# A change to a kernel

A Trainium2 kernel in raw Bass. Each change is traced through the code before it is run; then its result is given, and at the end why.

## The inputs

From the reference program:

~~~python
D_MODEL = 1024
BATCH = 1
SEQ = 1024
DEPTH = 2
N_A_LAYERS = DEPTH // 2
N_B_LAYERS = DEPTH - N_A_LAYERS
HG_HEADS = 8
HG_DK = 128
HG_DV = D_MODEL // HG_HEADS
HG_KEY_WIDTH = HG_HEADS * HG_DK
HG_VAL_WIDTH = HG_HEADS * HG_DV
HG_CHUNK = 64
SWA_Q_HEADS = 16
SWA_KV_HEADS = 4
SWA_GROUP = SWA_Q_HEADS // SWA_KV_HEADS
SWA_HEAD_DIM = 64
SWA_WIDTH = SWA_Q_HEADS * SWA_HEAD_DIM
SWA_KV_WIDTH = SWA_KV_HEADS * SWA_HEAD_DIM
WINDOW = 128
SWA_BLOCK = WINDOW
MEM_TOKENS = 256
MEM_HEADS = 4
MEM_HEAD_DIM = 128
MEM_WIDTH = MEM_HEADS * MEM_HEAD_DIM
ROPE_THETA = 10000.0
NORM_EPS = 1e-6
A_IN_SPLITS = (HG_KEY_WIDTH, HG_KEY_WIDTH, HG_VAL_WIDTH, HG_VAL_WIDTH, MEM_WIDTH, MEM_WIDTH)
B_IN_SPLITS = (SWA_WIDTH, SWA_WIDTH, MEM_WIDTH, MEM_WIDTH)
A_IN_WIDTH = sum(A_IN_SPLITS)
B_IN_WIDTH = sum(B_IN_SPLITS)
A_OUT_WIDTH = HG_VAL_WIDTH + MEM_WIDTH
B_OUT_WIDTH = SWA_WIDTH + MEM_WIDTH
kernel_name = "yoco_hgrn2_swa_sink_memory_trunk"
_drawn_inputs = setup_inputs
def setup_inputs(seed: int = 0) -> dict:
    key = jax.random.key(seed)
    ks = jax.random.split(key, 20)
    def nrm(k, shape, scale):
        return jax.random.normal(k, shape, jnp.float32) * scale
    x = nrm(ks[0], (BATCH, SEQ, D_MODEL), 1.0)
    mem = nrm(ks[1], (BATCH, MEM_TOKENS, D_MODEL), 1.0)
    offsets = jax.random.randint(ks[2], (BATCH, 1), 0, 4096, dtype=jnp.int32)
    positions = offsets + jnp.arange(SEQ, dtype=jnp.int32)[None, :]
    return {
        "x": x,
        "mem": mem,
        "positions": positions,
        "pre_norm_g": 1.0 + nrm(ks[3], (DEPTH, D_MODEL), 0.02),
        "post_norm_g": 1.0 + nrm(ks[4], (DEPTH, D_MODEL), 0.02),
        "mem_norm_g": 1.0 + nrm(ks[5], (DEPTH, D_MODEL), 0.02),
        "w_mem_kv": nrm(ks[6], (DEPTH, D_MODEL, 2 * MEM_WIDTH), D_MODEL ** -0.5),
        "a_w_in": nrm(ks[7], (N_A_LAYERS, D_MODEL, A_IN_WIDTH), D_MODEL ** -0.5),
        "a_lb_logits": nrm(ks[8], (N_A_LAYERS + 1, HG_KEY_WIDTH), 0.5),
        "a_out_norm_g": 1.0 + nrm(ks[9], (N_A_LAYERS, HG_VAL_WIDTH), 0.02),
        "a_w_out": nrm(ks[10], (N_A_LAYERS, A_OUT_WIDTH, D_MODEL), A_OUT_WIDTH ** -0.5),
        "kv_norm_g": 1.0 + nrm(ks[11], (D_MODEL,), 0.02),
        "w_kv_shared": nrm(ks[12], (D_MODEL, 2 * SWA_KV_WIDTH), D_MODEL ** -0.5),
        "b_w_in": nrm(ks[13], (N_B_LAYERS, D_MODEL, B_IN_WIDTH), D_MODEL ** -0.5),
        "b_sinks": nrm(ks[14], (N_B_LAYERS, SWA_Q_HEADS), 0.5),
        "b_w_out": nrm(ks[15], (N_B_LAYERS, B_OUT_WIDTH, D_MODEL), B_OUT_WIDTH ** -0.5),
    }
def setup_inputs(seed=0):
    import zlib
    import numpy as np
    out = dict(_drawn_inputs(seed))
    spreads = {}
    factors = {'mem_norm_g': 7.435, 'a_out_norm_g': 10.677, 'kv_norm_g': 17.197, 'b_sinks': 48.527}
    for name, (base, spread) in spreads.items():
        noise = np.random.default_rng([zlib.crc32(name.encode()), seed]).standard_normal(out[name].shape)
        drawn = base * np.exp(spread * noise) if base else spread * noise
        out[name] = __import__('jax').numpy.asarray(drawn.astype(out[name].dtype))
    for name, factor in factors.items():
        out[name] = (out[name] * factor).astype(out[name].dtype)
    return out
~~~

## The kernel

This version passes the check below. Parts that the changes do not touch are left out, as marked.

~~~python
from contextlib import ExitStack
import numpy as np
import concourse.bass as bass
from concourse import mybir
F32 = mybir.dt.float32
F32R = mybir.dt.float32r
I32 = mybir.dt.int32
U8 = mybir.dt.uint8
ACT = mybir.ActivationFunctionType
ALU = mybir.AluOpType
AX = mybir.AxisListType
P = 128
D = 1024
T = 1024
KB = D // P
HALF = 512
HEADS = 8
CH = T // P
LEVELS = 7
MT = 256
MH = 4
EB = 12
GROUPS = 4
DH = 64
EPS = 1e-6
BIG = float(2.0 ** 62)
MEM_SCALE = float(P) ** -0.5
SWA_SCALE = float(DH) ** -0.5
NEG = -1e38
PI = float(np.pi)
N_H = 0
N_AM = N_H + 4 * HEADS
N_AO = N_AM + 4 * MH
N_K = N_AO + KB
N_S = N_K + 4
# ... lines 36 to 42 stand in the diff
        self.n = base + 4 * stage + i
        self.before = base // 2 + 2 * stage + i // 2
def wait(eng, semaphore, value):
    if not (isinstance(value, int) and value <= 0):
        eng.wait_ge(semaphore, value)
def build(nc, x, mem, positions, pre_g, post_g, mem_g, w_mem, a_w_in, lb_logits, out_g, a_w_out, kv_g,
          w_kv, b_w_in, sinks, b_w_out, c_ident, c_level, c_window, c_freq, h_dram, k_dram, out):
    ctx = ExitStack()
    with ctx:
        def sem(name):
            return ctx.enter_context(nc.semaphore(name))
        def psum(name, shape, dt=F32):
            return ctx.enter_context(nc.psum_tensor(name, shape, dt))
        place = [-(-nc.sbuf_base // 64) * 64]
        def sb(name, shape, dt=F32, at=None):
            size = int(np.prod(shape[1:])) * (1 if dt == U8 else 4)
            if at is None:
                at = place[0]
                place[0] += -(-size // 64) * 64
            return nc.alloc_sbuf_tensor_at(name, shape, dt, offset=at)
        X = sb("X", [P, 16, T], F32R)
        O = sb("O", [P, EB, T])
        w_raw = sb("w_raw", [P, 2, EB, P])
        w_hi = sb("w_hi", [P, 2, EB, P], F32R)
        w_lo = sb("w_lo", [P, 2, EB, P], F32R)
        ident = sb("ident", [P, P])
        ones = sb("ones", [P, P])
        r2_at = place[0]
        level_mask = sb("level_mask", [P, LEVELS, HALF], U8)
        ST = sb("ST", [P, 2, P])
        R2 = sb("R2", [P, T], at=r2_at)
        assert r2_at + 4 * T <= place[0]
# ... lines 75 to 87 left out
        EL = sb("EL", [P, CH])
# ... lines 89 to 95 left out
        ROW = 4 * T
        def ar(name, row, shape, dt=F32):
            return sb(name, shape, dt, at=arena + int(row * ROW))
        CUM = ar("CUM", 0, [P, T])
        KK = ar("KK", 1, [P, T])
        Q = ar("Q", 2, [P, 2, T])
        E2 = ar("E2", 4, [P, 2, T])
        KH = ar("KH", 6, [P, 2, T])
        QH = ar("QH", 8, [P, 2, HALF])
        PT = ar("PT", 9, [P, T])
        TV = ar("TV", 10, [P, T])
        SQ = ar("SQ", 11, [P, HALF])
        RN = ar("RN", 11.5, [P, HALF])
        XS = E2
        RB0 = PT
        MHI = ar("MHI", 0, [P, KB, MT], F32R)
        MLO = ar("MLO", 2, [P, KB, MT], F32R)
        MP = ar("MP", 4, [P, 2, 2, MT])
        PTM = ar("PTM", 5, [P, 2, T])
        MS = [ar("MS0", 5, [P, KB, MT]), ar("MS1", 4, [P, KB, MT])]
        MSQ = [ar("MSQ0", 8, [P, 2, MT]), ar("MSQ1", 9.5, [P, 2, MT])]
        MQ = ar("MQ", 7, [P, T])
        MT1 = ar("MT1", 8, [P, T])
        KM = ar("KM", 9, [P, MT])
        TVM = ar("TVM", 9.25, [P, MT])
        VM = ar("VM", 9.5, [P, 2, P])
        RBM = [q[:, 0, :] for q in MSQ]
        ROPE_AT = 10
        rope_c = ar("rope_c", ROPE_AT, [P, T])
        rope_s = ar("rope_s", ROPE_AT + 1, [P, T])
        assert arena + (ROPE_AT + 2) * ROW <= nc.sbuf_usable_end, (arena, nc.sbuf_usable_end)
        OLO = ar("OLO", 0, [P, 8, T], F32R)
        HR = ar("HR", 0, [P, KB, T])
        RB = ar("RB", 8, [P, T])
        KST = ar("KST", 0, [P, 2, T])
        KP = ar("KP", 2, [P, 2, T])
        VALL = ar("VALL", 4, [P, CH, 2 * P])
        VG = ar("VG", 6, [P, CH, DH])
        QR = ar("QR", 6.5, [P, 2, T])
        PTS = ar("PTS", 8.5, [P, 2, 4, P])
        LMF = O[:, 8:12, :].rearrange("p a t -> p (a t)")[:, 0:LEVELS * HALF].rearrange("p (l t) -> p l t", l=LEVELS)
        T1 = O[:, 8, :]
        T2 = O[:, 9, :]
        VN = O[:, 10, :]
        KDT = O[:, 11, :]
        RA = O[:, 9, :]
# ... lines 142 to 148 stand in the diff
        MB = psum("MB", [P, HALF])
        SCF = SC[:, :, :].rearrange("p a t -> p (a t)")
        s_const = sem("s_const")
        s_x_in = [sem(f"s_x_in{e}") for e in range(KB)]
        s_memset = sem("s_memset")
        s_w_in = [sem("s_w_in0"), sem("s_w_in1")]
        s_w_scaled = sem("s_w_scaled")
        s_whi = sem("s_whi")
        s_wlo = sem("s_wlo")
        s_whi_x = sem("s_whi_x")
        s_wlo_x = sem("s_wlo_x")
        s_mm = sem("s_mm")
        s_lb = sem("s_lb")
        s_level = sem("s_level")
        s_lbd = sem("s_lbd")
        s_xsq = sem("s_xsq")
        s_xss = sem("s_xss")
        s_rb0 = sem("s_rb0")
        s_xs = sem("s_xs")
        s_xhi = sem("s_xhi")
        s_xlo = sem("s_xlo")
        s_h_out = [sem("s_h_out0"), sem("s_h_out1")]
        s_sg = sem("s_sg")
        s_clamp = sem("s_clamp")
        s_silu = sem("s_silu")
        s_k = sem("s_k")
        s_cum = sem("s_cum")
        s_tv = sem("s_tv")
        s_vT = sem("s_vT")
        s_vn = sem("s_vn")
# ... lines 179 to 269 left out
        s_spT = sem("s_spT")
# ... lines 271 to 284 left out
        def _(sp):
            for e in range(KB):
                sp.dma_start(O[:, e, :], x[:, e, :]).then_inc(s_x_in[e], 16)
            for dst, src in (
                (ident[:, :], c_ident), (window[:, :], c_window), (freq[:, :], c_freq),
# ... lines 290 to 333 left out
            def residual(layer, src, dst, stored):
# ... lines 335 to 337 left out
                for j in range(KB):
                    wait_row(sp, layer, j)
                    sp.dma_start(dst[:, j, :], O[:, j, :]).then_inc(stored[j % 2], 16)
# ... lines 341 to 343 left out
            with sp.Fori(0, GROUPS) as g:
                for i in range(4):
                    at = g * 2 + i % 2
                    load(Tile(N_S, g, i), part(b_w_in, at + KB if i < 2 else at))
# ... lines 348 to 355 left out
        def _(pe):
# ... lines 357 to 394 left out
            def hgrn_units(r):
                def v_turn(part):
                    def unit():
# ... lines 398 to 401 left out
                        for c in range(4):
                            at = (4 * part + c) * P
                            mm = nc.tensor.transpose(MB[:, c * P:(c + 1) * P], TV[:, at:at + P], ident[:, :])
# ... lines 405 to 418 left out
                def level(l):
                    def unit():
# ... lines 421 to 425 left out
                        for c in range(CH):
# ... lines 427 to 430 left out
                def kd_turn(part):
                    def unit():
# ... lines 433 to 437 left out
                        for c in range(4):
                            at = (4 * part + c) * P
                            mm = nc.tensor.transpose(MB[:, c * P:(c + 1) * P], E2[:, 0, at:at + P], ident[:, :])
                        mm.then_inc(s_kdT, 1)
                    return unit
                def chunk(c):
                    def unit():
# ... lines 445 to 454 left out
                        if c > 0:
                            pe.wait_ge(s_st, (CH - 1) * r + c)
# ... lines 457 to 460 left out
                        if c < CH - 1:
# ... lines 462 to 515 left out
            def mem_units(layer, m, last=False):
                r = MH * layer + m
                def v_turn():
                    pe.wait_ge(s_tvm, r + 1)
                    for a in range(2):
                        mm = nc.tensor.transpose(MB[:, a * P:(a + 1) * P], TVM[:, a * P:(a + 1) * P], ident[:, :])
                    mm.then_inc(s_vmT, 1)
                def scores(j):
                    def unit():
                        if j == 0:
                            pe.wait_ge(s_km, r + 1)
                            pe.wait_ge(s_mq, r + 1)
                        if j >= 2:
                            pe.wait_ge(s_mexp, 4 * r + j - 1)
                        for a in range(2):
                            at = (2 * j + a) * P
                            mm = nc.tensor.matmul(SC[:, j % 2, a * MT:(a + 1) * MT], MQ[:, at:at + P], KM[:, :],
                                                  start=True, stop=True)
                        mm.then_inc(s_msc, 1)
                    return unit
                def turn(j):
                    def unit():
# ... lines 538 to 542 left out
                        for b in range(2):
                            for a in range(2):
                                mm = nc.tensor.transpose(MB[:, (2 * b + a) * P:(2 * b + a + 1) * P],
                                                         MP[:, j % 2, a, b * P:(b + 1) * P], ident[:, :])
# ... lines 547 to 558 left out
                s, t, v = scores, turn, values
# ... lines 560 to 582 left out
            def out_phase(base, layer):
# ... lines 584 to 602 left out
                for half in range(2):
                    nc.tensor.matmul(SC[:, half, :], ones[:, :], O[:, 10, half * HALF:(half + 1) * HALF],
                                     start=True, stop=False)
                pe.wait_ge(s_ysq, KB * (layer + 1))
                for half in range(2):
                    mm = nc.tensor.matmul(SC[:, half, :], ones[:, :], O[:, 9, half * HALF:(half + 1) * HALF],
# ... lines 609 to 612 left out
            def row_ready(j):
# ... lines 614 to 616 left out
                for half in range(2):
                    mm = nc.tensor.matmul(SC[:, half, :], ones[:, :], O[:, 8 + j % 2, half * HALF:(half + 1) * HALF],
# ... lines 619 to 627 left out
            tile(Tile(N_K, 0, 3))
            for i in range(2):
                pe.wait_ge(s_tvs, i + 1)
                for part in range(2):
                    if i or part:
                        pe.wait_ge(s_vs, 2 * i + part)
                    for c in range(4):
                        at = (4 * part + c) * P
                        mm = nc.tensor.transpose(MB[:, c * P:(c + 1) * P], T1[:, at:at + P] if i == 0 else RA[:, at:at + P],
                                                 ident[:, :])
                    mm.then_inc(s_vsT, 1)
            def swa_units(r, begin=SWA_ROUNDS):
                def scores(b):
                    def unit():
                        if b == 0:
                            pe.wait_ge(s_kp, 16 * 4 * (r + 1))
                            pe.wait_ge(s_rot, 2 + 2 * r + 2)
                        for p in range(2):
                            if b:
                                pe.wait_ge(s_msk, 16 * r + 2 * b + p - 1)
                            lo = P if b == 0 else 0
                            sc = SC[:, p, :].rearrange("q (h k) -> q h k", h=2)
                            mm = nc.tensor.matmul(sc[:, :, lo:2 * P], QR[:, p, b * P:(b + 1) * P],
                                                  KP[:, :, (b - 1) * P + lo:(b + 1) * P], start=True, stop=True)
                            mm.then_inc(s_sc, 1)
                    return unit
                def turn(b, k):
                    def unit():
                        pe.wait_ge(s_spn, CH * r + b + 1)
                        if b:
# ... lines 658 to 664 stand in the diff
                    def unit():
                        pe.wait_ge(s_spt, 15 * r + 2 * b + 1)
                        if b == 0:
                            pe.wait_ge(s_vg, r + 1)
                        else:
                            pe.wait_ge(s_so, CH * r + b)
                        blocks = (1,) if b == 0 else (0, 1)
                        for odd in range(2):
                            for k in blocks:
                                heads = PTS[:, k, odd:4:2, :]
                                mm = nc.tensor.matmul(OB[odd * DH:(odd + 1) * DH, 0:2 * P],
                                                      VG[:, b - 1 + k, :], heads, start=(k == blocks[0]), stop=(k == 1))
                        mm.then_inc(s_spv, 1)
                    return unit
                steps = [{}, {}, {}, {}]
                def put(k, unit):
# ... lines 681 to 692 stand in the diff
            def swa_stage(g, units):
                tiles = [Tile(N_S, g, i) for i in range(4)]
                pe.wait_ge(s_rot, 2 + 2 * g - 1) if not (isinstance(g, int) and g == 0) else pe.wait_ge(s_tvs, 1)
                tile(tiles[0], units[0])
                pe.wait_ge(s_rot, 2 + 2 * g) if not (isinstance(g, int) and g == 0) else pe.wait_ge(s_tvs, 2)
                tile(tiles[1], units[1])
                pe.wait_ge(s_sgate, 2 * g + 1)
                tile(tiles[2], units[2])
                pe.wait_ge(s_sgate, 2 * g + 2)
                tile(tiles[3], units[3])
            swa_stage(0, (None,) * 4)
            with pe.Fori(1, GROUPS) as g:
                swa_stage(g, swa_units(g - 1))
            u = swa_units(GROUPS - 1, SWA_LAST_ROUNDS)
            pe.wait_ge(s_rot, 2 + 2 * GROUPS - 1)
            tile(Tile(N_BM, 0, 0), u[0])
            pe.wait_ge(s_rot, 2 + 2 * GROUPS)
            tile(Tile(N_BM, 0, 1), u[1])
            for e in range(KB):
                mem_sum(1, e)()
            alone(u[2:])
            mem_phase(N_BM, 1)
            out_phase(N_BO, 1)
        @block.scalar
        def _(act):
            A = nc.scalar.activation
            def w_high(t, scaled=None, rows=slice(0, KB), extra=False):
                act.wait_ge(s_w_in[t.slot], 16 * (t.before + 1))
                if scaled is not None:
                    act.wait_ge(s_w_scaled, scaled)
                wait(act, s_mm, t.n - 1)
                A(w_hi[:, t.slot, rows, :], w_raw[:, t.slot, rows, :], ACT.Copy).then_inc(s_whi_x if extra else s_whi, 1)
# ... lines 725 to 731 left out
            for e in range(KB):
# ... lines 733 to 735 left out
                A(KH[:, e % 2, :], O[:, e, :], ACT.Square).then_inc(s_xsq, 1)
            act.wait_ge(s_lbd, 1)
            A(lbt[:, :, :], lb2[:, :, :], ACT.Exp).then_inc(s_lb, 1)
            w_high(Tile(N_H, 0, 0))
# ... lines 740 to 747 left out
            def hgrn_steps(r):
# ... lines 749 to 760 left out
                def q_decay():
                    act.wait_ge(s_hat, LEVELS * r + 6)
                    A(E2[:, 1, :], CUM[:, :], ACT.Exp).then_inc(s_dec, 1)
                    A(EL[:, :], CUM[:, P - 1:T:P], ACT.Exp).then_inc(s_el, 1)
# ... lines 765 to 813 left out
            def head_stage(h, project, attend):
# ... lines 815 to 820 left out
                w_high(tiles[1])
# ... lines 822 to 828 left out
                w_high(tiles[2])
# ... lines 830 to 851 left out
                w_high(tiles[3])
# ... lines 853 to 864 left out
                if project:
                    w_high(Tile(N_H, h + 1, 0))
# ... lines 867 to 885 left out
            def mem_attend(layer, m):
# ... lines 887 to 890 left out
                def exps(j):
                    act.wait_ge(s_mneg, 4 * r + j + 1)
                    for a in range(2):
                        e = A(MP[:, j % 2, a, :], SC[:, j % 2, a * MT:(a + 1) * MT], ACT.Exp, scale=MEM_SCALE,
                              bias=sm_neg[:, j % 2, a:a + 1], accum_out=sm_den[:, j % 2, a:a + 1])
                    e.then_inc(s_mexp, 1)
# ... lines 897 to 899 left out
                return v_copy, exps, p_copy
            def mem_stage(base, layer, m, project, attend, gain, last=False):
                r = MH * layer + m
                if attend:
                    v_copy, exps, p_copy = mem_attend(layer, m - 1)
                    act.wait_ge(s_mm, Tile(base, m, 0).n)
                    A(TVM[:, :], Z[:, 1, 0:MT], ACT.Copy).then_inc(s_tvm, 1)
                if project and attend:
                    w_high(Tile(base, m, 1), 20 + 2 * m + 2 if gain else None)
                if attend:
                    v_copy()
                    exps(0)
                    exps(1)
                    p_copy(0)
                    exps(2)
                    p_copy(1)
                    exps(3)
                    p_copy(2)
                    p_copy(3)
                if project and attend:
                    w_high(Tile(base, m, 2))
# ... lines 921 to 925 left out
                if project:
                    if attend:
                        w_high(Tile(base, m, 3))
# ... lines 929 to 931 left out
                    if gain and not last:
                        w_high(Tile(base, m + 1, 0), 20 + 2 * m + 3)
                    else:
                        w_high(Tile(base, m + 1, 0))
# ... lines 936 to 945 left out
            def out_phase(base, layer):
                v_copy, exps, p_copy = mem_attend(layer, MH - 1)
                def split(*rows):
                    for e in rows:
                        A(X[:, e, :], O[:, e, :], ACT.Copy).then_inc(s_ohi, 1)
# ... lines 951 to 954 left out
                else:
                    act.wait_ge(s_so, CH * GROUPS)
                w_high(Tile(base, 0, 0), rows=slice(KB, EB), extra=True)
                v_copy()
                split(0, 1, 2)
                exps(0)
                exps(1)
# ... lines 962 to 964 left out
                exps(2)
                p_copy(1)
                split(5)
                exps(3)
# ... lines 969 to 973 left out
                def one(s, i, last=False):
                    t = Tile(base, s, i)
                    j = 4 * s + i
                    if not last:
                        w_high(Tile(base, s, i + 1) if i < 3 else Tile(base, s + 1, 0), rows=slice(0, EB))
                    elif layer == 0:
                        w_high(Tile(N_K, 0, 0), 1)
# ... lines 981 to 983 left out
                    A(O[:, 8 + i % 2, :], Z[:, i % 2, :], ACT.Square).then_inc(s_ysq, 1)
                    A(O[:, j, :], Z[:, i % 2, :], ACT.Copy, scale=post_col[:, layer, j:j + 1]).then_inc(s_y, 1)
# ... lines 986 to 989 left out
                    one(1, i, last=(i == 3))
                    if layer == 0 and i == 0:
                        act.wait_ge(s_rtg, 1)
                        A(rope_s[:, :], rope_s[:, :], ACT.Sin)
                        A(rope_c[:, :], rope_c[:, :], ACT.Sin).then_inc(s_rope, 1)
                        nc.scalar.preload_act_table_set("natural_log_exp_and_others")
                act.wait_ge(s_yss, layer + 1)
                A(RB[:, :], SCF, ACT.Ln, scale=1.0 / D, bias=eps_c[:, :])\
                    .then_inc(s_rbl, 1)
                act.wait_ge(s_rbl, layer + 1)
                A(RB[:, :], RB[:, :], ACT.Exp, scale=-0.5).then_inc(s_rb, 1)
            mem_phase(N_AM, 0)
            out_phase(N_AO, 0)
            w_high(Tile(N_K, 0, 1), 2)
            for j in range(KB):
                wait_row(act, 0, j)
                A(X[:, j, :], O[:, j, :], ACT.Copy).then_inc(s_xhi, 1)
                if j >= 2:
                    act.wait_ge(s_hss, j - 1)
                A(O[:, 8 + j % 2, :], O[:, j, :], ACT.Square).then_inc(s_hsq, 1)
            act.wait_ge(s_hss, KB)
            A(R2[:, :], SCF, ACT.Ln, scale=1.0 / D, bias=eps_c[:, :]).then_inc(s_rb2l, 1)
            act.wait_ge(s_rb2l, 1)
            A(R2[:, :], R2[:, :], ACT.Exp, scale=-0.5).then_inc(s_rb2, 1)
            w_high(Tile(N_K, 0, 2), 3)
            w_high(Tile(N_K, 0, 3), 4)
            w_high(Tile(N_S, 0, 0), 5)
            for i in range(2):
                for part in range(2):
                    act.wait_ge(s_vsT, 2 * i + part + 1)
                    A(VALL[:, 4 * part:4 * part + 4, i * P:(i + 1) * P], MB[:, :], ACT.Copy).then_inc(s_vs, 1)
# ... lines 1021 to 1027 stand in the diff
                          accum_out=sm_den[:, b % 2, h:h + 1])
                    A(sm_snk[:, b % 2, :], sm_snk[:, b % 2, :], ACT.Exp).then_inc(s_sexp, 1)
                def p_copy(b, k):
                    act.wait_ge(s_spT, 15 * r + (2 * b + k if b else 1))
                    if b:
                        act.wait_ge(s_spv, CH * r + b)
                    A(PTS[:, k, :, :], MB[:, :], ACT.Copy).then_inc(s_spt, 1)
                return exps, p_copy
            def swa_stage(g, project, attend):
                tiles = [Tile(N_S, g, i) for i in range(4)]
                if attend:
                    exps, p_copy = swa_attend(g - 1)
                def rounds(i0, i1):
                    for i in range(i0, i1):
                        copies(i)
                        if i < CH:
                            exps(i)
                def copies(i, halves=(0, 1)):
                    for k in halves:
                        if i > 2 or (i == 2 and k == 1):
                            p_copy(i - 2, k)
                def gate(i, step):
                    if step == 0:
                        act.wait_ge(s_zs, 2 * g + i + 1)
                        wait(act, s_sgate, 2 * g + i)
                        A(T1, Z[:, i, :], ACT.Exp, scale=-1.0).then_inc(s_ssg, 1)
                    else:
                        act.wait_ge(s_sclamp, 2 * g + i + 1)
                        A(T1, T1, ACT.Ln, bias=1.0).then_inc(s_ssg, 1)
                        act.wait_ge(s_ssg, 6 * g + 3 * i + 2)
                        A(T1, T1, ACT.Exp, scale=-1.0).then_inc(s_ssg, 1)
# ... lines 1059 to 1106 stand in the diff
                        act.wait_ge(s_vs, 4)
                    else:
                        act.wait_ge(s_spv, CH * g)
                    A(VG[:, :, :], VALL[:, :, bass.ds(g * DH, DH)], ACT.Copy).then_inc(s_vg, 1)
            swa_stage(0, True, False)
            with act.Fori(1, GROUPS) as g:
                swa_stage(g, True, True)
            swa_stage(GROUPS, False, True)
            mem_phase(N_BM, 1)
            out_phase(N_BO, 1)
        @block.vector
        def _(dve):
            TT = nc.vector.tensor_tensor
            STT = nc.vector.scalar_tensor_tensor
            TS = nc.vector.tensor_scalar
            def w_low(t, rows=slice(0, KB), extra=False):
                dve.wait_ge(s_whi_x if extra else s_whi, (1 + (t.n > N_AO)) if extra else t.n + 1)
                TT(w_lo[:, t.slot, rows, :], w_raw[:, t.slot, rows, :], w_hi[:, t.slot, rows, :].bitcast(F32),
                   ALU.subtract).then_inc(s_wlo_x if extra else s_wlo, 1)
            nc.vector.memset(ones[:, :], 1.0).then_inc(s_memset, 1)
            nc.vector.memset(eps_c[:, :], EPS).then_inc(s_memset, 1)
            dve.wait_ge(s_const, 16 * (N_CONST - 1))
            nc.vector.tensor_copy(level_mask[:, :, :], LMF).then_inc(s_level, 1)
            TT(lb[:, :], lb2[:, 0, :], lb2[:, 1, :], ALU.max).then_inc(s_memset, 1)
            dve.wait_ge(s_memset, 3)
            TT(lb2[:, :, :], lb2[:, :, :], bc(lb[:, :], 2), ALU.subtract).then_inc(s_lbd, 1)
            dve.wait_ge(s_lb, 1)
            TT(lb[:, :], lbt[:, 0, :], lbt[:, 1, :], ALU.add).then_inc(s_lbd, 1)
            dve.wait_ge(s_lbd, 2)
            nc.vector.reciprocal(lb[:, :], lb[:, :]).then_inc(s_lbd, 1)
# ... lines 1137 to 1141 left out
            for e in range(KB + 1):
                if 2 <= e < KB:
                    dve.wait_ge(s_xlo, e - 1)
                if e < KB:
                    STT(XS[:, e % 2, :], O[:, e, :], pre_col[:, 0, e:e + 1], RB0[:, :], ALU.mult, ALU.mult)\
# ... lines 1147 to 1154 left out
            def hgrn_steps(r):
                def dif(l):
# ... lines 1157 to 1163 left out
                    TT(e, c, c[:, :, half - 1:half].to_broadcast([P, T // (2 * half), 2 * half]), ALU.subtract)\
                        .then_inc(s_dif, 1)
                def dif_end():
                    dve.wait_ge(s_hat, LEVELS * r + LEVELS)
                    c = CUM[:, :].rearrange("p (n b) -> p n b", b=P)
                    TT(E2[:, 0, :].rearrange("p (n b) -> p n b", b=P), c[:, :, P - 1:P].to_broadcast([P, CH, P]), c,
                       ALU.subtract).then_inc(s_dif, 1)
                def diagonal(part):
                    dve.wait_ge(s_diag, 2 * r + part + 1)
                    TT(PT[:, part * HALF:(part + 1) * HALF].rearrange("p (c t) -> p c t", c=4),
                       SC[:, part, :].rearrange("p (c t) -> p c t", c=4), bc(ident[:, :], 4), ALU.mult)\
# ... lines 1175 to 1187 left out
                def state(c):
                    dve.wait_ge(s_stm, (CH - 1) * r + c + 1)
# ... lines 1190 to 1192 left out
                    else:
                        dve.wait_ge(s_el, r + 1)
                        dve.wait_ge(s_st, (CH - 1) * r + c)
                        i = STT(ST[:, (c + 1) % 2, :], ST[:, c % 2, :], EL[:, c:c + 1], st, ALU.mult, ALU.add)
                    i.then_inc(s_st, 1)
                def gate(part):
                    o = O[:, bass.ds(r, 1), part * HALF:(part + 1) * HALF]
# ... lines 1200 to 1202 left out
            def mem_gate(layer):
                r = MH * layer
                dve.wait_ge(s_msg, 3 * r + 3)
                TT(O[:, 8, :], Z[:, 0, :], T1, ALU.mult).then_inc(s_mgate, 1)
            def head_stage(h, project, attend):
# ... lines 1208 to 1238 left out
                if project:
                    clamp(T1, s_sg, 10 * h + 4, s_clamp)
                    dve.wait_ge(s_sg, 10 * h + 6)
                    TT(O[:, bass.ds(h, 1), :], Z[:, 1:2, :], T1.unsqueeze(1), ALU.mult).then_inc(s_silu, 1)
# ... lines 1243 to 1261 left out
                if project:
                    dve.wait_ge(s_sg, 10 * h + 10)
                    for c in range(CH):
# ... lines 1265 to 1286 left out
            def mem_attend(layer, m):
# ... lines 1288 to 1301 left out
                def gate(half):
                    dve.wait_ge(s_mpv, 2 * r + half + 1)
                    o = O[:, bass.ds(m + 8, 1), half * HALF:(half + 1) * HALF]
                    TT(o, OB[:, :].unsqueeze(1), o, ALU.mult).then_inc(s_mo, 1)
                return maximum, normalise, gate
            def mem_stage(base, layer, m, project, attend):
# ... lines 1308 to 1321 left out
                if project and attend:
# ... lines 1323 to 1328 left out
                    TT(O[:, bass.ds(m + 8, 1), :], Z[:, 0:1, :], MT1[:, :].unsqueeze(1), ALU.mult).then_inc(s_mgate, 1)
# ... lines 1330 to 1377 left out
            def out_phase(base, layer):
                maximum, normalise, gate = mem_attend(layer, MH - 1)
                def split(*rows):
                    for e in rows:
                        dve.wait_ge(s_ohi, EB * layer + e + 1)
                        lo = X[:, 12 + e, :] if e < 4 else OLO[:, e - 4, :]
                        TT(lo, O[:, e, :], X[:, e, :].bitcast(F32), ALU.subtract).then_inc(s_olo, 1)
# ... lines 1385 to 1411 left out
                for i, j in enumerate(DVE_ROWS[layer]):
                    dve.wait_ge(s_hr[j], 16 * (layer + 1))
                    TT(O[:, j, :], O[:, j, :], RB[:, :], ALU.mult).then_inc(s_yn, 1)
                    dve.wait_ge(s_yn, layer * len(DVE_ROWS[0]) + i + 1)
                    TT(O[:, j, :], O[:, j, :], HR[:, j, :], ALU.add).then_inc(s_h, 1)
                    if layer == 0:
                        until = max(0, j - 1) if i + 1 < len(DVE_ROWS[0]) else KB
                        for e in range(low, until):
                            dve.wait_ge(s_xhi, KB + e + 1)
                            TT(X[:, 8 + e, :], O[:, e, :], X[:, e, :].bitcast(F32), ALU.subtract).then_inc(s_xlo, 1)
                        low = until
            mem_phase(N_AM, 0)
            out_phase(N_AO, 0)
            w_low(Tile(N_K, 0, 1))
            dve.wait_ge(s_rope, 1)
            dve.wait_ge(s_rb2, 1)
            TT(rope_c[:, :], rope_c[:, :], R2[:, :], ALU.mult).then_inc(s_rt, 1)
            TT(rope_s[:, :], rope_s[:, :], R2[:, :], ALU.mult).then_inc(s_rt, 1)
            dve.wait_ge(s_rt, 18)
            def rotate(slot, before, to, ra):
                z = Z[:, slot, :]
                wait(dve, s_rot, before)
                TT(ra, z, rope_c[:, :], ALU.mult).then_inc(s_ra, 1)
                TT(z, z, rope_s[:, :], ALU.mult).then_inc(s_ra, 1)
                dve.wait_ge(s_ra, 2 * (before + 1))
                TT(to[0:64, :], ra[0:64, :], Z[64:128, slot, :], ALU.subtract)
                TT(to[64:128, :], ra[64:128, :], Z[0:64, slot, :], ALU.add).then_inc(s_rot, 1)
            for i in range(2):
                w_low(Tile(N_K, 0, i + 2))
                dve.wait_ge(s_mm, N_K + i + 1)
                rotate(i, i, KST[:, i, :], RA)
            for i, to in enumerate((T1, RA)):
                dve.wait_ge(s_mm, N_K + 3 + i)
                if i:
                    dve.wait_ge(s_rot, 2)
                TT(to, Z[:, i, :], R2[:, :], ALU.mult).then_inc(s_tvs, 1)
                if i == 0:
                    w_low(Tile(N_S, 0, 0))
            for stored in s_h_out:
                dve.wait_ge(stored, 16 * KB // 2)
# ... lines 1452 to 1460 stand in the diff
                           bc(window[:, lo:], 2), ALU.add).then_inc(s_msk, 1)
                    dve.wait_ge(s_msk, 16 * r + 2 * b + 2)
                    nc.vector.tensor_reduce(sm_max[:, b % 2, :], sm[:, :, lo:], AX.X, ALU.max).then_inc(s_smax, 1)
                    dve.wait_ge(s_smax, CH * r + b + 1)
                    sink = sink_b[:, bass.ds(4 * r, 4)]
                    STT(sm_max[:, b % 2, :], sm_max[:, b % 2, :], SWA_SCALE, sink, ALU.mult, ALU.max).then_inc(s_sm, 1)
                    dve.wait_ge(s_sm, 2 * (CH * r + b) + 1)
                    TT(sm_snk[:, b % 2, :], sink, sm_max[:, b % 2, :], ALU.subtract).then_inc(s_sm, 1)
# ... lines 1469 to 1475 stand in the diff
                    nc.vector.reciprocal(sm_inv[:, b % 2, :], sm_den[:, b % 2, :]).then_inc(s_sinv, 1)
                    dve.wait_ge(s_sinv, CH * r + b + 1)
                    for h in range(4):
                        i = TS(sm[:, h, lo:], sm[:, h, lo:], sm_inv[:, b % 2, h:h + 1], None, ALU.mult)
                    i.then_inc(s_spn, 1)
                def gate(b):
                    dve.wait_ge(s_spv, CH * r + b + 1)
                    o = O[:, bass.ds(2 * r, 2), b * P:(b + 1) * P]
                    TT(o, OB[:, 0:2 * P].rearrange("p (a t) -> p a t", a=2), o,
                       ALU.mult).then_inc(s_so, 1)
                return mask, normalise, gate
# ... lines 1487 to 1498 stand in the diff
                    dve.wait_ge(s_mm, Tile(N_S, g, i).n + 1)
                    TT(Z[:, i, :], Z[:, i, :], R2[:, :], ALU.mult).then_inc(s_zs if project else s_mz, 1)
                def silu(i):
                    dve.wait_ge(s_ssg, 6 * g + 3 * i + 3)
                    TT(O[:, bass.ds(2 * g + i, 1), :], Z[:, i:i + 1, :], T1.unsqueeze(1), ALU.mult).then_inc(s_sgate, 1)
                if attend:
# ... lines 1505 to 1550 stand in the diff
            swa_stage(GROUPS, False, True)
            mem_phase(N_BM, 1)
            out_phase(N_BO, 1)
        @block.gpsimd
        def _(pool):
            GT = nc.gpsimd.tensor_tensor
            pool.wait_ge(s_xss, KB)
            nc.gpsimd.memset(KH[:, :, :], 0.0).then_inc(s_kz, 1)
            pool.wait_ge(s_kz, 1)
            def hgrn(r):
                q1 = Q[:, bass.ds(r % 2, 1), :].rearrange("p a t -> p (a t)")
                pool.wait_ge(s_silu, 2 * r + 1)
                for l in range(LEVELS):
                    half = 1 << l
                    def halves(ap):
                        return ap.rearrange("p (n f i) -> p n f i", f=2, i=half)
                    e = halves(E2[:, l % 2, :])
                    pool.wait_ge(s_dec, 9 * r + l + 1)
                    if l >= 2:
                        pool.wait_ge(s_lev, LEVELS * r + l - 1)
                    GT(halves(KH[:, l % 2, :])[:, :, 0, :], halves(KK[:, :])[:, :, 0, :], e[:, :, 0, :], ALU.mult)
                    GT(QH[:, l % 2, :].rearrange("p (n i) -> p n i", i=half), halves(q1)[:, :, 1, :], e[:, :, 1, :],
                       ALU.mult).then_inc(s_hat, 1)
                pool.wait_ge(s_dec, 9 * r + 8)
                pool.wait_ge(s_diag, 2 * r + 2)
                pool.wait_ge(s_hat, LEVELS * (r + 1))
                GT(q1, q1, E2[:, 1, :], ALU.mult).then_inc(s_qc, 1)
                pool.wait_ge(s_dec, 9 * r + 9)
                GT(E2[:, 0, :], KK[:, :], E2[:, 0, :], ALU.mult).then_inc(s_kd, 1)
                for part in range(2):
                    o = O[:, bass.ds(r, 1), part * HALF:(part + 1) * HALF]
# ... lines 1582 to 1587 left out
            def out_phase(layer):
                acc = O[:, 10, :]
                for j in range(KB - 1):
                    pool.wait_ge(s_ysq, KB * layer + j + 1)
                    if j == 0:
                        nc.gpsimd.tensor_copy(acc, O[:, 8, :]).then_inc(s_acc, 1)
                    else:
                        pool.wait_ge(s_acc, (KB - 1) * layer + j)
                        GT(acc, acc, O[:, 8 + j % 2, :], ALU.add).then_inc(s_acc, 1)
# ... lines 1597 to 1600 left out
                for i, j in enumerate(POOL_ROWS[layer]):
                    pool.wait_ge(s_hr[j], 16 * (layer + 1))
                    GT(O[:, j, :], O[:, j, :], RB[:, :], ALU.mult).then_inc(s_yp, 1)
                    pool.wait_ge(s_yp, layer * len(POOL_ROWS[0]) + i + 1)
                    GT(O[:, j, :], O[:, j, :], HR[:, j, :], ALU.add).then_inc(s_hp, 1)
# ... lines 1606 to 1610 left out
            pool.dma_start(RTI[:, :], positions.to_broadcast([P, T])).then_inc(s_pos, 16)
# ... lines 1612 to 1614 left out
            scale(Tile(N_S, 0, 0), pre_col[:, 1, :])
# ... lines 1616 to 1624 left out
            def swa(g, first=False):
                for i in range(1, 4):
                    scale(Tile(N_S, g, i), pre_col[:, 1, :])
                scale(Tile(N_S, g + 1, 0), pre_col[:, 1, :])
# ... lines 1629 to 1646 left out
def constants():
    ident = np.eye(P, dtype=np.float32)
    s = np.arange(P)[:, None]
    level = np.zeros((P, LEVELS, CH, P // 2), np.float32)
# ... lines 1651 to 1659 left out
    return {"c_ident": ident, "c_level": level.reshape(P, LEVELS, HALF), "c_window": window, "c_freq": freq}
# ... lines 1661 to 1667 left out
def _features(a):
    return a.T.reshape(-1, P, a.shape[0]).transpose(1, 0, 2)
# ... lines 1670 to 1682 left out
def kernel(**inputs):
# ... lines 1684 to 1691 left out
    args.append(nc.dram_tensor("h_scratch", (P, KB, T), F32, kind="Internal").ap())
    args.append(nc.dram_tensor("k_scratch", (GROUPS, 2, DH // 2, T), F32, kind="Internal").ap())
    args.append(nc.dram_tensor("out_0", (P, KB, T), F32, kind="ExternalOutput").ap())
    build(nc, *args)
    r = run(nc, [arrays], core_ids=[0])
    return np.ascontiguousarray(r.results[0]["out_0"].transpose(2, 1, 0).reshape(1, T, D))
~~~

## The check

Each version is built for the chip and then run in the instruction-level simulator with its race detector on. The run must end, and the outputs must be finite and agree with the reference within bounds. A version can fail by a data race, a semaphore race, a deadlock, NaN or inf, wrong values, a read of memory that it has not written, or a refusal by the build. The simulator fills memory that was never written with NaN and refuses most reads of bytes that still belong to an earlier tile.

## Change 1, to the kernel above

~~~diff
--- before.py
+++ after.py
@@ -36,7 +36,7 @@
 N_BM = N_S + 4 * GROUPS
 N_BO = N_BM + 4 * MH
 SWA_ROUNDS = (3, 6, 9, 12, 15, 18, 21, 23, 26, 29)
-SWA_LAST_ROUNDS = (3, 5, 6, 8, 9, 11, 12, 16, 18, 20)
+SWA_LAST_ROUNDS = (3, 4, 6, 7, 9, 10, 12, 13, 16, 18)
 class Tile:
     def __init__(self, base, stage, i):
         self.slot = i % 2
@@ -142,7 +142,7 @@
         MX = O[:, 9, :].rearrange("p (a t) -> p a t", a=2)
         RTI = ar("RTI", 9, [P, T], I32)
         RTK = ar("RTK", 9, [P, T])
-        SM = O[:, 10:12, :]
+        SM = [O[:, 10, :], O[:, 11, :], ar("SM2", 0, [P, T])]
         Z = psum("Z", [P, 2, T])
         SC = psum("SC", [P, 2, HALF])
         OB = psum("OB", [P, HALF])
@@ -658,7 +658,7 @@
                             pe.wait_ge(s_spt, 15 * r + 2 * b - 1 + k)
                         for h in range(4):
                             mm = nc.tensor.transpose(MB[:, h * P:(h + 1) * P],
-                                                     SM[:, b % 2, (2 * h + k) * P:(2 * h + k + 1) * P], ident[:, :])
+                                                     SM[b % 3][:, (2 * h + k) * P:(2 * h + k + 1) * P], ident[:, :])
                         mm.then_inc(s_spT, 1)
                     return unit
                 def values(b):
@@ -681,12 +681,12 @@
                     steps[k // KB].setdefault(k % KB, []).append(unit)
                 for i, k in enumerate(begin):
                     b = i - 2
+                    if i < CH:
+                        put(k, scores(i))
                     if b > 0:
                         put(k, turn(b, 0))
                     if b >= 0:
                         put(k + 1, turn(b, 1))
-                    if i < CH:
-                        put(k + 1, scores(i))
                     if b >= 0:
                         put(min(k + 2, 4 * KB - 1), values(b))
                 return steps
@@ -1021,7 +1021,7 @@
             def swa_attend(r):
                 def exps(b):
                     lo = P if b == 0 else 0
-                    sm = SM[:, b % 2, :].rearrange("p (h k) -> p h k", h=4)
+                    sm = SM[b % 3].rearrange("p (h k) -> p h k", h=4)
                     act.wait_ge(s_sneg, CH * r + b + 1)
                     for h in range(4):
                         A(sm[:, h, lo:], sm[:, h, lo:], ACT.Exp, scale=SWA_SCALE, bias=sm_neg[:, b % 2, h:h + 1],
@@ -1059,48 +1059,40 @@
                 scaled = 4 + 4 * g
                 w_high(tiles[1], scaled + 2)
                 if attend:
-                    rounds(0, 1)
+                    rounds(0, 2)
                 w_high(tiles[2], scaled + 3 if project else None)
                 if project:
                     gate(0, 0)
                 else:
                     gate_step(1, 0)
                 if attend:
-                    exps(1)
-                    copies(2)
+                    rounds(2, 3)
                 if project:
                     gate(0, 1)
                 else:
                     gate_step(1, 1)
                     gate_step(1, 2)
                 if attend:
-                    copies(3, (0,))
-                    exps(2)
-                    copies(3, (1,))
-                    exps(3)
+                    rounds(3, 5)
                 if project:
                     w_high(tiles[3], scaled + 4)
-                if attend:
-                    copies(4)
-                if project:
                     gate(1, 0)
                 if attend:
-                    exps(4)
                     copies(5)
                 if project:
                     gate(1, 1)
                 if attend:
                     exps(5)
                     rounds(6, 7)
+                    copies(7)
+                if project:
+                    w_high(Tile(N_S, g + 1, 0), scaled + 5)
+                if attend:
+                    exps(7)
                     if not project:
                         w_high(tiles[3])
                         mem_squares(1)
                         mem_inverse(1)
-                    copies(7)
-                if project:
-                    w_high(Tile(N_S, g + 1, 0), scaled + 5)
-                if attend:
-                    exps(7)
                     rounds(CH, CH + 2)
                 if project:
                     if isinstance(g, int) and g == 0:
@@ -1452,9 +1444,9 @@
             def swa_attend(r):
                 def mask(b):
                     lo = P if b == 0 else 0
-                    sm = SM[:, b % 2, :].rearrange("p (h k) -> p h k", h=4)
-                    if b >= 2:
-                        dve.wait_ge(s_spT, 15 * r + 2 * (b - 2) + 1)
+                    sm = SM[b % 3].rearrange("p (h k) -> p h k", h=4)
+                    if b >= 3:
+                        dve.wait_ge(s_spT, 15 * r + 2 * (b - 3) + 1)
                     for p in range(2):
                         dve.wait_ge(s_sc, 16 * r + 2 * b + p + 1)
                         TT(sm[:, 2 * p:2 * p + 2, lo:], SC[:, p, :].rearrange("p (h k) -> p h k", h=2)[:, :, lo:],
@@ -1469,7 +1461,7 @@
                     TS(sm_neg[:, b % 2, :], sm_max[:, b % 2, :], -1.0, None, ALU.mult).then_inc(s_sneg, 1)
                 def normalise(b):
                     lo = P if b == 0 else 0
-                    sm = SM[:, b % 2, :].rearrange("p (h k) -> p h k", h=4)
+                    sm = SM[b % 3].rearrange("p (h k) -> p h k", h=4)
                     dve.wait_ge(s_sexp, CH * r + b + 1)
                     TT(sm_den[:, b % 2, :], sm_den[:, b % 2, :], sm_snk[:, b % 2, :], ALU.add).then_inc(s_sden, 1)
                     dve.wait_ge(s_sden, CH * r + b + 1)
@@ -1487,12 +1479,11 @@
             def swa_stage(g, project, attend):
                 if attend:
                     mask, normalise, gate = swa_attend(g - 1)
-                def begin(i):
+                def round_(i):
+                    if attend and i < CH:
+                        mask(i)
                     if attend and 1 <= i <= CH:
                         normalise(i - 1)
-                def end(i):
-                    if attend and i < CH:
-                        mask(i)
                     if attend and i >= 2:
                         gate(i - 2)
                 def scale(i):
@@ -1505,46 +1496,38 @@
                     dve.wait_ge(s_mm, Tile(N_S, g, 0).n)
                     rotate(1, 2 + 2 * (g - 1) + 1, QR[:, 1, :], RA)
                 w_low(Tile(N_S, g, 1))
-                end(0)
-                begin(1)
+                round_(0)
+                round_(1)
                 w_low(Tile(N_S, g, 2))
                 scale(0)
-                end(1)
+                round_(2)
                 if project:
                     clamp(T1, s_ssg, 6 * g + 1, s_sclamp)
                 else:
                     clamp(T1, s_msg, 3 * MH + 1, s_mclamp)
-                begin(2)
-                end(2)
+                round_(3)
                 if project:
                     silu(0)
                 else:
                     mem_gate(1)
-                begin(3)
-                end(3)
-                begin(4)
+                round_(4)
                 if project:
                     w_low(Tile(N_S, g, 3))
                     scale(1)
-                end(4)
-                if project:
                     clamp(T1, s_ssg, 6 * g + 4, s_sclamp)
-                begin(5)
-                end(5)
+                round_(5)
                 if project:
                     silu(1)
-                for i in range(6, CH):
-                    begin(i)
-                    end(i)
+                round_(6)
+                round_(7)
                 w_low(Tile(N_S, g + 1, 0) if project else Tile(N_S, g, 3))
-                begin(CH)
-                end(CH)
+                round_(CH)
                 if project:
                     dve.wait_ge(s_mm, Tile(N_S, g, 2).n + 1)
                     rotate(0, 2 + 2 * g, QR[:, 0, :], RA)
                 else:
                     mem_prepare(1)
-                end(CH + 1)
+                round_(CH + 1)
             swa_stage(0, True, False)
             with dve.Fori(1, GROUPS) as g:
                 swa_stage(g, True, True)
~~~

### Trace

1. The diff in order.
   - `SWA_LAST_ROUNDS` is denser in time.
   - `SM` goes from two slots (O rows 10, 11) to three. The new `SM2` is a [128,1024] fp32 alias at arena row 0.
   - PE `turn` indexes `b % 3`. `scores(i)` moves from key k+1 to key k, ahead of the turns.
   - ACT `exps` uses `b % 3`. The ACT stage regroups its rounds, and the last stage's `w_high(tiles[3])`, `mem_squares` and `mem_inverse` move behind `exps(7)`.
   - DVE `mask` waits on `s_spT` for b-3. `normalise` uses `b % 3`. `round_` runs mask(i), normalise(i-1), gate(i-2).

2. Who holds arena row 0 when `SM2` is first written?
   - Row 0 is shared by CUM, KST[:,0], HR[:,0], OLO and MHI. KP starts at row 2, VALL at 4, VG at 6, QR at 6.5 and PTS at 8.5 (ending at 9.5), so the live SWA tensors stay clear of it.
   - KST[:,0] leaves by DMA to k_scratch. The first write of `SM2` is mask(2), which waits on `s_sc`. Its scores sit behind `pe.wait_ge(s_kp, 16 * 4 * (r + 1))`.
   - For the first group those KP loads read only one head that came from KST[:,0], so the store of that head must precede them. The GpSimd lines of that store are left out; loading correct K requires that order for this head, and that the first KP load also waits for the rest of KST[:,0] is likely.
   - Every byte of `SM2` is covered: mask(2) has lo=0 and writes all 1024 columns before exps(2) reads them.

3. Is `SM2` free when row 0 is next reused? Its last user is b=5 (2 and 5 are the only b%3==2 below 8). DVE's `mem_prepare(1)` follows round_(8), whose gate(6) waits for values(6), behind turn(5,1) on PE. ACT's `mem_phase` comes after p_copy(7,1). HR loads belong to the later out phase. Ordered.

4. Slot reuse inside a group.
   - mask(3) rewrites slot 0 and waits `s_spT >= 15r + 1`, the single turn of block 0. mask(4) waits 15r+3, both turns of block 1. mask(7) waits 15r+9, and block 4's last turn is increment 1+2*4 = 9.
   - exps and normalise of b-3 precede their own turns.
   - Between groups, slots 0, 1 and 2 were last read by turns 6, 7 and 5. DVE's gate(7) waited for values(7), behind all of them.

5. Do the two-slot statistics survive mask running before normalise(i-1)?
   - mask(2) overwrites sm_max, sm_neg and sm_snk slot 0. normalise(0) ran in round 1 after waiting `s_sexp` for exps(0), so ACT's reads are over.
   - exps(2) writes sm_den slot 0 after `s_sneg` of mask(2). normalise(0)'s reciprocal was already waited on through `s_sinv`.
   - At b=7, slot 1 belonged to b=5, finished in round 6. The pattern holds.

6. PSUM. scores(b), pair p, waits `16r + 2b + p - 1`. For b=1, p=0 that is 1, mask(0) pair 0; for p=1 it is 2. The SC guard survives the move. MB: turn(b,0) waits `s_spt` 2b-1, the copy (b-1,1). OB: values(b) waits gate(b-1). Each guard is by bank.

7. The looped stage, by hand.
   - PE keys: s0@3, s1@6 | s2@9, t(0,1)@10, v0@11, s3 and t(1,0)@12, t(1,1)@13, v1@14, s4 and t(2,0)@15 | t(2,1)@16, v2@17, s5@18, v3@20, s6@21, v4, s7 and t(5,0)@23 | t(5,1)@24, v5@25, v6@28, v7@31.
   - DVE round_(1) needs exps(0) and s1; both precede the end of tile 0. ACT then does `w_high(tiles[2])`, which waits for tile 0.
   - Tile 2 needs silu(0), behind round_(3): s3@12, exps(2) and v1@14, all in tile 1. ACT releases `gate(0,1)` before rounds(3,5), so silu(0) never waits for t(2,1)@16.
   - Round 4 needs v2@17, with tile 2 running. Tile 3 needs silu(1), behind round_(5): v3@20. `w_high(tiles[3])` follows exps(4), which needs mask(4).
   - ACT's copies(7) includes t(5,1)@24 in tile 3. Tile 3 waits for silu(1) and w_low 3, both already released. The ring does not close.

8. The last stage, u[0]. i=2 at 6 gives s2@6, t(0,1)@7, v0@8; i=3 at 7 gives s3@7, t(1,0)@7. s3 waits mask(2), behind `scale(0)`, which waits for tile 0's `s_mm`. t(1,0) waits p_copy(0,1), behind ACT's `w_high(tiles[2])`, which also waits for tile 0. Does key 7 run before the tile's final increment, making a cycle?
   - The body of `tile` is left out, but the old schedule answers it. s2 sat at key 7 (6+1) and waited mask(1), which followed `w_low(Tile(N_S, g, 2))` and `scale(0)`, so on tile 0 as well. That version ran to the end, so key 7 units follow the increment.

9. The last stage, u[1].
   - k=8: v0, then t(1,1), which needs p_copy(1,0). ACT reaches that after gate_step(1,1), whose clamp follows gate(0); v0 is already issued.
   - k=9: v1, s4, t(2,0). k=10: t(2,1), s5, t(3,0). s5 waits mask(4), behind mem_gate and gate(1); both are released.
   - k=11: v2, then t(3,1), whose p_copy(3,0) needs v2. k=12: v3, s6, t(4,0). k=13: t(4,1), s7, t(5,0). k=14: v4, t(5,1). k=15: v5.
   - Units at one key append in order of i, which puts each value before the turn depending on it.

10. The moved memory squares. PE runs `mem_sum(1, e)` after u[1] and needs ACT's squares, now behind copies(7) and exps(7).
    - copies(7) needs t(5,1)@14; exps(7) needs mask(7), s7@13. Both lie in u[1]. DVE reaches mask(7) after gate(4), v4@14. No cycle.
    - `w_low` of tile 3 follows gate(5), v5@15, also before mem_sum. gate(6) needs v6@18, after mem_sum, and ACT has issued the squares by then.
    - Which PSUM region mem_sum uses is left out. v5 now precedes it instead of v4, and s7 is also earlier. A fixed count there would matter, but no printed line shows one.

11. Operands. `SM[0]` and `SM[1]` are views of O; `SM[2]` is the tensor that `ar` returns, with `.rearrange` and `[:, ...]` applied directly. The other rearranges shown start from an indexed view. The language's own notation applies `rearrange` to a tensor, so no printed line makes this a refusal. It stays a residual risk. The arena end is unchanged. The transposes read fp32 SBUF and write PSUM, which is legal for TensorE.

12. Weighing. No ring of waits closes, slot reuse is counted correctly and the statistics stay guarded. The riskiest new access is mask(2) writing `SM2` over KST; the `s_kp` wait in scores(0) closes it. The open items are mem_sum's hidden bank and the bare handle's `rearrange`. The forecast is that the version passes.

Verdict before the run: it passes the check (chance of passing: 74 in 100).

### Result

The version passed the check.

## Why change 1 passed

A near version deadlocked:

~~~text
DeadlockException: Deadlock detected!
simulate(): machine quiescent with 48 timeline(s) still parked — deadlock:
  core 0 I-3545: parked on SemWait { wait: SyncWait { sync_type: semaphore, id: 237, ant_name: Some("s_spt"), wait_mode: sem_ge_imm, wait_value: Some(55), wait_reg: None }, receive_overhead_ns: 29 }
  core 0 I-5543: parked on SemWait { wait: SyncWait { sync_type: semaphore, id: 117, ant_name: Some("s_mm"), wait_mode: sem_ge_imm, wait_value: Some(78), wait_reg: None }, receive_overhead_ns: 8 }
[cut]
~~~

From that version to this one:

~~~diff
--- before.py
+++ after.py
@@ -1085,13 +1085,13 @@
                     exps(5)
                     rounds(6, 7)
+                    copies(7)
+                if project:
+                    w_high(Tile(N_S, g + 1, 0), scaled + 5)
+                if attend:
+                    exps(7)
                     if not project:
                         w_high(tiles[3])
                         mem_squares(1)
                         mem_inverse(1)
-                    copies(7)
-                if project:
-                    w_high(Tile(N_S, g + 1, 0), scaled + 5)
-                if attend:
-                    exps(7)
                     rounds(CH, CH + 2)
                 if project:
~~~

The tightest place is the last stage. `SWA_LAST_ROUNDS` now begins round 7 at key 13, so `turn(5, 1)` falls at key 14, inside `tile(Tile(N_BM, 0, 1), u[1])`. It waits `s_spt` 15·3 + 2·5 − 1 + 1 = 55, which `p_copy(5, 0)` in ACT's `copies(7)` supplies.

In the near version `w_high(tiles[3])` stood before `copies(7)`. With N_S = 60, `tiles[3].n` is 79, so `wait(act, s_mm, t.n - 1)` asks for 78: the completion of tile number 77, the one carrying `u[1]`. PE needed the copy to reach that increment, and ACT needed the increment to reach the copy. The message shows exactly 55 on `s_spt` and 78 on `s_mm`; I-3545 is likely PE's turn and I-5543 ACT's `w_high`.

Here `copies(7)` and `exps(7)` come first. The copies allow `turn(5, 1)` and `values(5)` at key 15, and tile 77 can finish before ACT asks for it.

In the starting kernel the early `w_high(tiles[3])` was harmless: round 7 began at key 16, so both turns of block 5 lay after tile 77. The deciding rule, that an in-order queue must not wait on an event needing its own later instruction, comes from the code and the message. The Trainium skill's PSUM page also states that ScalarE's queue is strict FIFO.

On a chip. No chip run of this version is shown, and a pass in the simulator leaves that open.

The trace in hindsight. The forecast was right. Steps 9 and 10 decided the last stage: step 10 placed `copies(7)` and `exps(7)` against keys 14 and 13 and found no cycle. It did not mention the `s_mm` 78 wait in `w_high(tiles[3])`, the edge that hung the near version; it followed the squares and tile 3's `w_low`.

The recounted keys, `s_spT` counts 1, 3 and 9, the score waits 1 and 2, and the `b % 3` slots agree with the code.

Step 2 inferred the KST store order from left-out GpSimd lines. Step 8 inferred the tile increment's place from the old schedule. Step 10 left `mem_sum`'s bank open. The pass settles, for build and simulator, the `SM2` `rearrange`, the KST order and that bank.

To carry over. When a unit is moved to an earlier key so that it falls inside a tile, ahead of the tile's final increment, check that the copy it waits for stands before any `w_high` on ACT's queue that waits for that tile's `s_mm` increment.
